# A change to a kernel

A Trainium2 kernel in raw Bass. Each change is traced through the code before it is run; then its result is given, and at the end why.

## The inputs

From the reference program:

~~~python
D_MODEL = 1024
BATCH = 1
SEQ = 512
DEPTH = 2
N_MIXERS = 2
N_NSA_LAYERS = (DEPTH + N_MIXERS - 1) // N_MIXERS
N_SSD_LAYERS = DEPTH // N_MIXERS
NSA_HEADS = 16
NSA_HEAD_DIM = 64
NSA_KV_GROUPS = 4
NSA_HEADS_PER_GROUP = NSA_HEADS // NSA_KV_GROUPS
COMP_BLOCK = 32
COMP_STRIDE = 16
COMP_HIDDEN = 256
SEL_BLOCK = 64
N_SELECT = 16
N_LOCAL_BLOCKS = 2
WINDOW = 512
N_BRANCHES = 3
WIN_Q_BLOCK = 128
SEL_Q_BLOCK = 16
NSA_Q_DIM = NSA_HEADS * NSA_HEAD_DIM
NSA_KV_DIM = NSA_KV_GROUPS * NSA_HEAD_DIM
NSA_PROJ_DIM = NSA_Q_DIM + 2 * N_BRANCHES * NSA_KV_DIM + NSA_HEADS * N_BRANCHES
SSD_EXPAND = 2
SSD_D_INNER = SSD_EXPAND * D_MODEL
SSD_HEAD_DIM = 64
SSD_HEADS = SSD_D_INNER // SSD_HEAD_DIM
SSD_GROUPS = 4
SSD_STATE = 128
SSD_CONV = 4
SSD_CHUNK = 128
SSD_CONV_DIM = SSD_D_INNER + 2 * SSD_GROUPS * SSD_STATE
SSD_PROJ_DIM = SSD_D_INNER + SSD_CONV_DIM + SSD_HEADS
FFN_HIDDEN = 2816
FFN_CONV = 3
RMS_EPS = 1e-6
NEG_INF = -1e30
SEL_FORCE = 1e9
DEPTH_2 = 1
CHUNK = 64
def setup_inputs(seed=0):
    out = dict(first_inputs(seed))
    for name, value in second_inputs(seed + 1).items():
        if name != "x":
            out[name + "_2"] = value
    return out
def setup_inputs(seed=0):
    import zlib
    import numpy as np
    out = dict(_drawn_inputs(seed))
    spreads = {}
    factors = {'ssd_conv_b': 3.601, 'ssd_d': 3.685, 'ada_b_2': 3.679, 'norm_gains_2': 8.0}
    for name, (base, spread) in spreads.items():
        noise = np.random.default_rng([zlib.crc32(name.encode()), seed]).standard_normal(out[name].shape)
        drawn = base * np.exp(spread * noise) if base else spread * noise
        out[name] = __import__('jax').numpy.asarray(drawn.astype(out[name].dtype))
    for name, factor in factors.items():
        out[name] = (out[name] * factor).astype(out[name].dtype)
    return out
~~~

## The kernel

This version passes the check below. Parts that the changes do not touch are left out, as marked.

~~~python
from contextlib import ExitStack
import numpy as np
import concourse.bass as bass
from concourse import mybir
F32 = mybir.dt.float32
F32R = mybir.dt.float32r
ALU = mybir.AluOpType
ACT = mybir.ActivationFunctionType
AX = mybir.AxisListType
P = 128
S = 512
NT = S // P
D = 1024
KD = D // P
# ... lines 15 to 33 left out
HELD = 4
# ... lines 35 to 48 left out
PANELS, PLACE, AT = [], [], {}
# ... lines 50 to 55 left out
SEAMS = ["NSA_OUT", "DOWN1", "SSD_OUT", "DOWN2", "CONV_OUT", "DOWN3"]
# ... lines 57 to 77 left out
def held_panel(name, t):
    return AT[name, t, last_part(name)]
def last_of(name):
    return held_panel(name, TILES[name] - 1)
def cols_of(half):
    return slice(half * S // 2, (half + 1) * S // 2)
# ... lines 84 to 90 left out
EV, MV = {}, {}
# ... lines 92 to 95 left out
MV = {_name: 8 * _n for _n, _name in enumerate(SEAMS)}
HV = {_name: HELD * _n for _n, _name in enumerate(SEAMS)}
RES = {_name: 16 * _n for _n, _name in enumerate(SEAMS)}
# ... lines 99 to 103 left out
HEAD, TAIL = 0, 1
# ... lines 105 to 115 left out
PQ_AT = {n: 7 * k for k, n in enumerate(SQ_AT)}
# ... lines 117 to 139 left out
USERS, TURN_AT, PACK_AT, SCORE_AT = [], {}, {}, {}
# ... lines 141 to 167 left out
        self.eng, self.sem, self.n, self.off = eng, sem, 0, 0
# ... lines 169 to 172 left out
    def wait(self, value=None):
        self.eng.wait_ge(self.sem, self.n + self.off if value is None else value)
def build(nc, w8, w22, xT, params, heads, w_cmp, w_ada, out):
    with ExitStack() as ctx:
        def sem(name):
            return ctx.enter_context(nc.semaphore(name))
        base = [16512]
        def sb(name, shape, dt=F32, at=None):
            size = 4 * int(np.prod(shape[1:]))
            size = (size + 31) // 32 * 32
            if at is None:
                at = base[0]
                base[0] += size
            assert at + size <= 229344, (name, at + size)
            t = nc.alloc_sbuf_tensor_at(name, shape, dt, offset=at)
            where[name] = at
            return t
# ... lines 190 to 197 left out
        tmp = sb("tmp", [P, 2, S])
# ... lines 199 to 204 left out
        gmod = sb("gmod", [P, 4, KD])
        root, rt, eps = small[:, 4:8], small[:, 8:12], small[:, 26:27]
        arena = (base[0] + 511) // 512 * 512
        def at(kb):
            return arena + int(kb * 1024)
        xhi = sb("xhi", [P, KD, S], F32R, at(0))
        xlo = sb("xlo", [P, KD, S], F32R, at(16))
        m_x = sb("m_x", [P, KD, S], F32, at(0))
# ... lines 213 to 221 left out
        WIN = 32
# ... lines 223 to 245 left out
        gt = sb("gt", [P, S], F32, where["tmp"])
        w_gate = sb("w_gate", [P, KD, 64], F32, at(120.25))
        sel2 = sb("sel2", [P, 48], F32, at(122.5))
        hg = sb("hg", [P, 2, 4, 32], F32, where["tmp"] + 2048)
# ... lines 250 to 259 left out
        btoks = [sb("btok0", [P, 4, P], F32, where["tmp"]), sb("btok1", [P, 4, P], F32, at(24))]
# ... lines 261 to 276 left out
        acs = sb("acs", [P, 3, NT, SH], F32, at(122.25))
        gst = sb("gst", [P, 3, 4 * NT], F32, at(124))
        dw = sb("dw", [P, 5, NT, SH], F32, at(102))
        cc = sb("cc", [P, KD, S], F32, at(32))
        cy = sb("cy", [P, KD, S], F32, at(48))
        yc_hi = sb("yc_hi", [P, KD, S], F32R, at(64))
        yc_lo = sb("yc_lo", [P, KD, S], F32R, at(80))
# ... lines 284 to 289 stand in the diff
        stat_ps, bc_ps = bank[5], bank[4]
        s_raw = [sem(f"raw_landed{k}") for k in range(RAWS)]
        s_x = [sem(f"x_tile_landed{k}") for k in range(KD)]
        s_first = sem("first_half_panel_landed")
        s_first_hi = sem("first_half_panel_hi")
        s_first_lo = sem("first_half_panel_lo")
        s_gain = sem("gains_landed")
# ... lines 297 to 300 left out
        s_pe = sem("panels_multiplied")
        s_ev = sem("in_tiles_taken")
        s_m = sem("out_tiles_taken")
# ... lines 304 to 307 left out
        s_h = sem("residual_updated")
        s_hd = sem("residual_updated_by_dve")
# ... lines 310 to 322 left out
        s_add = sem("updates_scaled")
# ... lines 324 to 387 left out
        s_y = sem("y_made")
        s_gq = sem("group_squares_made")
        s_gs = sem("group_sums_made")
        s_gn = sem("group_norm_steps")
        s_gr = sem("group_roots_made")
        s_gb = sem("group_rstd_spread")
        s_yk = sem("y_kept")
# ... lines 395 to 400 stand in the diff
        block = ctx.enter_context(nc.Block())
        def segs(U):
            if U // 2 == 1:
                return xbuf[U][:, :]
            return (ebuf if U // 2 % 2 == 0 and U >= 2 else sqr)[:, U % 2, :]
        def y_bank(G):
            return bank[3 - G % 2]
# ... lines 408 to 421 left out
        def turn_bank_free(eng, n):
            if n >= 2 and USERS[n - 2] == "turn":
                eng.wait_ge(s_tk, turns_to(n - 1))
            elif n >= 2:
                eng.wait_ge(s_csm, USERS[:n - 1].count("score"))
        def gates_of(t):
            at_ = 24 * (t // 4) + 3 * (t % 4)
            return slice(at_, at_ + 13, 12)
# ... lines 430 to 433 left out
        def out_bank(name, t):
            return OUT_BANKS.get(name, (2, 3, 0, 1, 0, 1, 2, 3))[t]
        def in_ring_left(before, name):
            last = {IN_RING[c % 6]: c for c in range(TILES[before])}
            return [[(s_ev, EV[before] + last[out_bank(name, t)] + 1)] for t in range(8)]
        def out_banks_left(name):
            last = {out_bank(name, t): t for t in range(8)}
            return [[(s_m, MV[name] + last[b] + 1)] if b in last else [] for b in IN_RING]
        def stat_bank(q, half):
            return (bank[7], bank[3])[half] if q in ON_PE else stat_ps
        def bc_bank(q):
            return bank[2] if q in ON_PE else bc_ps
        @block.sync
        def _(sp):
            sp.dma_start(par[:, 0:64], params[:, 0:64]).then_inc(s_gain, 16)
            def load(g):
                src, at_, off, nb = PANELS[g]
                if g >= RAWS:
                    sp.wait_ge(s_raw[g % RAWS], 16 * (g // RAWS))
                    sp.wait_ge(s_lo, g - RAWS + 1)
                panel_of = (w8 if src == "w8" else w22)[at_][:, off * P:(off + nb) * P]
                sp.dma_start(raw[g % RAWS][:, 0:nb * P], panel_of).then_inc(s_raw[g % RAWS], 16)
            def load_ada(n):
                if n >= ADA_RING:
                    sp.wait_ge(s_ada_w[n % ADA_RING], 16 * (n // ADA_RING))
                    sp.wait_ge(s_ada_k, n - ADA_RING + 1)
                sp.dma_start(ada_w[:, n % ADA_RING, :], w_ada[n // KD, n % KD])\
                    .then_inc(s_ada_w[n % ADA_RING], 16)
            def load_tokens(j):
                sp.dma_start(h[:, j, :], xT[:, j, :]).then_inc(s_x[j], 16)
            def store_rows(rows, tile, made, n):
                sp.wait_ge(made, 1)
                sp.dma_start(rows.rearrange("c h t -> h c t"), tile[:, :, :]).then_inc(s_stored, 16)
                sp.wait_ge(s_stored, 16 * n)
            def row_of(rows, U):
                return rows[U // 8, 4 * (U % 8):4 * (U % 8) + 4, :].rearrange("h t -> (h t)")\
                    .unsqueeze(0).to_broadcast([P, S])
            def spread_row(U):
                if U >= 4:
                    sp.wait_ge(s_rl, U - 3)
                sp.dma_start(rowb[U % 4][:, :], row_of(cum_rows, U)).then_inc(s_row[U % 4], 16)
            def spread_exp_row(U):
                sp.wait_ge(s_y, U - 3)
                sp.dma_start(xbuf[U % 4][:, :], row_of(exp_rows, U)).then_inc(s_xrow[U % 4], 16)
            def scan_rows(first, last):
                for U in range(first, last):
                    if U < 8 * NT:
                        spread_row(U)
                    if U == 10:
                        sp.wait_ge(s_cv, 40)
                    if U >= 10:
                        spread_exp_row(U - 2)
            sp.dma_start(raw[0][:, 0:D // 2], w8[0][:, 0:D // 2]).then_inc(s_first, 16)
            load_tokens(1)
            sp.dma_start(raw[0][:, D // 2:D], w8[0][:, D // 2:D]).then_inc(s_raw[0], 16)
            for j in (3, 5, 7):
                load_tokens(j)
            for g, j in ((1, 3), (2, 5)):
                sp.wait_ge(s_x[j], 16)
                load(g)
            sp.wait_ge(s_x[KD - 1], 16)
            sp.dma_start(par[:, 64:NPAR], params[:, 64:NPAR]).then_inc(s_in, 16)
            sp.dma_start(pos_t[:, :], params[:, NPAR:NPAR + NPOS]).then_inc(s_in, 16)
            scan_at = START["SSD_OUT"]
            for g in range(RAWS, TOTAL):
                load(g)
                if g == START["SSD_IN"] + 8:
                    sp.wait_ge(s_pe, START["SSD_IN"])
                    sp.dma_start(hpar[:, 0:2, :].rearrange("p a h -> p (a h)"), heads.to_broadcast([P, 2 * SH]))\
# ... lines 503 to 511 left out
                for half, name in enumerate(("DOWN1", "DOWN2")):
                    k = g - START[name] - 7
                    if 0 <= k < 16:
                        sp.wait_ge(s_pe, START[name])
                        for n in (2 * k, 2 * k + 1):
                            load_ada(KD * ADA_HALF * half + n)
            at_ = RES["DOWN3"]
# ... lines 519 to 531 stand in the diff
            chain(pool.memset(small[:, 30:31], 0.0))
            chain(pool.memset(ident[:, :], 0.0))
            chain(pool.memset(ones[:, :], 1.0))
            chain(pool.memset(mbig[:, :], 0.0))
            chain(pool.memset(mcmp[:, :, :], 0.0))
            chain(pool.memset(rowok[:, :], 1.0))
            chain(pool.memset(pcmp[:, :, :, :, :], 0.0))
# ... lines 539 to 552 left out
            def add_update(name, half, js=range(KD)):
                for j in js:
                    pool.wait_ge(s_add, RES[name] + KD * half + j + 1)
                    hs = cols_of(half)
                    pool.tensor_tensor(h[:, j, hs], tmp[:, j % 2, hs], h[:, j, hs], ALU.add).then_inc(s_h, 1)
            pool.wait_ge(s_sq, 1)
            pool.memset(vz[:, :, :, :], 0.0).then_inc(s_vz, 1)
            for name in ("NSA_OUT", "DOWN1"):
                add_update(name, HEAD)
                add_update(name, TAIL)
            def decay_state(G):
# ... lines 564 to 566 left out
                pool.tensor_tensor(state[:, hs, :], state[:, hs, :],
                                   acs[:, 2, c, hs].unsqueeze(2).to_broadcast([P, 8, HD]),
                                   ALU.mult).then_inc(s_sm, 1)
            def decay_x(G):
# ... lines 571 to 574 left out
                pool.tensor_tensor(xdec[:, hs, :], xdt[:, hs, :],
                                   acs[:, 1, c, hs].unsqueeze(2).to_broadcast([P, 4 if c else 8, HD]),
                                   ALU.mult).then_inc(s_xdec, 1)
            pool.wait_ge(s_dec, 1)
            for G in range(4 * NT):
                c, g = G // 4, G % 4
                for U in (2 * G, 2 * G + 1) if c else ():
                    pool.wait_ge(s_xrow[U % 4], 16 * ((U - 8) // 4 + 1))
                    b = xbuf[U % 4][:, :].rearrange("p (a l) -> p a l", a=4)
                    pool.tensor_tensor(b, b, cv[:, 4 + g, c * P:(c + 1) * P].unsqueeze(1).to_broadcast([P, 4, P]),
                                       ALU.mult).then_inc(s_cx, 1)
                if G < 4 * (NT - 1):
                    decay_x(G)
                if 4 <= G - 1 < 4 * (NT - 1):
                    decay_state(G - 1)
# ... lines 590 to 597 stand in the diff
                for t in tiles_of(half):
                    mm = pe.matmul(to[:, t:t + 1], src[:, t * P:(t + 1) * P], ones[:, 0:1],
                                   start=first and t == tiles_of(half)[0], stop=last, skip_group_check=True)
                return mm
            def sums_before(q):
                pe.wait_ge(s_sq, SUMMED[q, None])
# ... lines 604 to 618 left out
            def spread(q, half):
                pe.wait_ge(s_rt, NORM[q, half])
                for t in tiles_of(half):
                    mm = pe.matmul(bc_bank(q)[:, t * P:(t + 1) * P], rt[:, t:t + 1].to_broadcast([P, P]), ident[:, :],
                                   start=True, stop=True)
                mm.then_inc(s_bc, 1)
            def spread_after(q, half, name):
                if half == TAIL:
                    pe.wait_ge(s_add, RES[name] + KD)
# ... lines 628 to 636 left out
            def product(bk, g, kb, k, last, hi, lo, tok=slice(0, S), split=False):
                w = g % SLOTS
                cols = slice(kb * P, (kb + 1) * P)
                pe.matmul(bk[:, tok], whi[w][:, cols], hi[:, k, tok], start=k == 0, stop=False,
                          skip_group_check=split)
                pe.matmul(bk[:, tok], whi[w][:, cols], lo[:, k, tok], start=False, stop=False,
                          skip_group_check=split)
                return pe.matmul(bk[:, tok], wlo[w][:, cols], hi[:, k, tok], start=False, stop=last,
# ... lines 645 to 650 left out
            def project_in(name, q, freed, between=(), in_head=(), third=None):
# ... lines 652 to 658 left out
                def lead(half, tiles, hooks=()):
                    for kb in range(KD):
                        pe.wait_ge(s_xt, XT[name] + KD * half + kb + 1)
                        for t in tiles:
                            if kb == 0 and half == HEAD:
                                tile_free(t)
                            mm = product(in_bank(t), panel(name, t), kb, kb, kb == KD - 1, xhi, xlo, cols_of(half))
                            if half == TAIL and kb == KD - 1:
                                mm.then_inc(s_pe, 1)
# ... lines 668 to 677 left out
                for t in range(first, TILES[name]):
# ... lines 679 to 682 left out
                    if panel(name, t) == DT_PANEL:
                        dt_tile(in_bank(t)).then_inc(s_pe, 1)
# ... lines 685 to 691 left out
                    mm.then_inc(s_pe, 1)
            def project_out(name, hi, lo, q, freed, skip=0, only=None, ada=None, between=(), in_tail=()):
                head, parts = FIRST[name], PARTS[name]
                def bank_of(t):
                    return bank[out_bank(name, t)]
                def tile_free(t):
                    for earlier in range(t):
                        if out_bank(name, earlier) == out_bank(name, t):
                            pe.wait_ge(s_m, MV[name] + earlier + 1)
# ... lines 701 to 703 left out
                def block_of(t, p, kb, tok=slice(0, S)):
                    k = parts[p][0] + kb
                    return product(bank_of(t), panel(name, t, p), kb, k,
                                   k == parts[-1][0] + parts[-1][1] - 1, hi, lo, tok, t >= TILES[name] - HELD)
                def whole_part(t, p):
# ... lines 709 to 716 left out
                    mm.then_inc(s_pe, 1)
                def lead_block(t, p, kb):
# ... lines 719 to 723 left out
                    if kb == parts[p][1] - 1:
                        mm.then_inc(s_pe, 1)
# ... lines 726 to 746 left out
                held = range(TILES[name] - HELD, TILES[name])
# ... lines 748 to 754 left out
                for half in (HEAD, TAIL):
                    for t in held:
# ... lines 757 to 772 left out
                        mm.then_inc(s_half if half == HEAD else s_pe, 1)
# ... lines 774 to 776 left out
            for c in range(3):
# ... lines 778 to 785 left out
                mm.then_inc(s_pe, 1)
            sums_before(Q_NSA_PRE)
            def whole(c, b, halfway=None):
# ... lines 789 to 793 left out
                mm.then_inc(s_pe, 1)
            whole(3, 3, spread)
            pe.wait_ge(s_rb, 1)
            for c in range(V_FIRST, V_FIRST + 4):
# ... lines 798 to 808 left out
                mm.then_inc(s_pe, 1)
            def compress_in(kv):
# ... lines 811 to 814 left out
                for hh in range(2):
                    for m in range(16):
                        at_ = (m % 8) * (WIN + 2) + m // 8
# ... lines 818 to 828 left out
            mm.then_inc(s_pe, 1)
# ... lines 830 to 879 left out
            def turn(s, unit):
                qt, n = step_of(s)[1], TURN_AT[s] + unit
                turn_bank_free(pe, n)
                for k, g in enumerate(turned_units(s)[unit]):
                    pe.wait_ge(s_P, 4 * s + g + 1)
                    for kb in range(qt + 1):
                        at_ = (k * (qt + 1) + kb) * P
# ... lines 887 to 914 left out
            def filler(i):
                for c, kb in FILLER.get(i, ()):
# ... lines 917 to 920 left out
                    if kb == KD - 1:
                        mm.then_inc(s_pe, 1)
# ... lines 923 to 987 left out
            def products_cb(G):
                c, g = G // 4, G % 4
                tok = slice(c * P, (c + 1) * P)
# ... lines 991 to 1101 left out
        def _(act):
            chain = Chain(act, s_act)
            def weight_hi(g):
# ... lines 1105 to 1107 left out
                if g in (GATE_PANEL, DT_PANEL):
                    act.activation(small[:, 14:15], par[:, 0:1], ACT.Copy).then_inc(s_hi, 1)
                    return
                act.wait_ge(s_raw[g % RAWS], 16 * (g // RAWS + 1))
                if g >= SLOTS:
                    act.wait_ge(s_pe, g - SLOTS + 1)
                act.activation(whi[g % SLOTS][:, 0:n], raw[g % RAWS][:, 0:n], ACT.Copy).then_inc(s_hi, 1)
# ... lines 1115 to 1118 left out
            def stats_keep(q):
                act.wait_ge(s_bc, NORM[q, None])
                act.activation(rstd_b[:, :], bc_ps[:, :], ACT.Copy).then_inc(s_rb, 1)
# ... lines 1122 to 1125 left out
            def project_out(name, m, q):
# ... lines 1127 to 1129 left out
                for g in range(START[name], held_panel(name, TILES[name] - HELD)):
                    t, p = PLACE[g]
                    if p == last_part(name):
                        act.wait_ge(s_pe, g + 1)
                        act.activation(m[:, t, :], bank[out_bank(name, t)][:, :], ACT.Copy).then_inc(s_m, 1)
# ... lines 1135 to 1144 left out
            def last_square(name, t, half):
                act.activation(sqr[:, 0, cols_of(half)], bank[out_bank(name, t)][:, cols_of(half)], ACT.Square)\
                    .then_inc(s_last, 1)
            def take_tail(name, m, k):
                t = TILES[name] - HELD + k
                act.wait_ge(s_pe, held_panel(name, t) + 1)
                if k == HELD - 1:
                    last_square(name, t, TAIL)
                take(name, m, t, TAIL).then_inc(s_m, 1)
                if k < HELD - 1:
                    weight_hi(held_panel(name, t) + SLOTS)
            def plain_seam(before, m, q, gain, added):
                def operand(half, js):
                    for j in js:
                        act.wait_ge(s_h, RES[before] + KD * half + j + 1)
# ... lines 1160 to 1177 left out
            def ffn_up(name, layer, hidden_before, q):
                st, ev = START[name], EV[name]
                def first_tap(c):
                    k = layer * 44 + c
                    act.wait_ge(s_ev, ev + c + 1)
                    act.activation(tmp[:, c % 2, :], upad[:, c % 2, 2:2 + S], ACT.Identity,
                                   scale=col("ffn_w", 3 * k + 2), bias=col("ffn_b", k)).then_inc(s_tap, 1)
                def post(c):
                    t = c // 2
                    if c % 2 == 0:
                        act.wait_ge(s_cg, layer * KF + t + 1)
                        act.activation(sg[:, :], tmp[:, 0, :], ACT.Silu).then_inc(s_sg, 1)
                    else:
                        act.wait_ge(s_hid, hidden_before + t + 1)
                        act.activation(hid_hi[:, t, :], hid[:, :], ACT.Copy).then_inc(s_xh, 1)
# ... lines 1193 to 1213 left out
            act.activation(whi[0][:, 0:half], raw[0][:, 0:half], ACT.Copy).then_inc(s_first_hi, 1)
            act.wait_ge(s_gain, 16)
            for j in range(KD):
                act.wait_ge(s_x[j], 16)
                act.activation(xhi[:, j, :], h[:, j, :], ACT.Copy, scale=col("gains", j)).then_inc(s_xh, 1)
                if j == 1:
                    act.wait_ge(s_raw[0], 16)
                    act.activation(whi[0][:, half:D], raw[0][:, half:D], ACT.Copy).then_inc(s_hi, 1)
# ... lines 1222 to 1229 left out
            act.activation(csil[:, 0:1], csil[:, 0:1], ACT.Copy).then_inc(s_csil, 1)
# ... lines 1231 to 1274 left out
            def compressed_exps(t):
                act.wait_ge(s_cd, t + 1)
                p = pcmp[:, t % 2, :, :, 0:NC].rearrange("p a q c -> p (a q) c")
                act.activation(p, p, ACT.Exp, scale=QSCALE).then_inc(s_ce, 1)
            def keep_turned(s):
# ... lines 1280 to 1282 left out
                for u, gs in enumerate(turned_units(s)):
                    at_ = TURN_AT[s] + u
                    act.wait_ge(s_T, turns_to(at_ + 1))
# ... lines 1286 to 1288 left out
                if s % 4 == 0:
                    t, at_ = s // 4, PACK_AT[s // 4]
                    act.wait_ge(s_T, turns_to(at_ + 1))
                    if t >= 2:
                        act.wait_ge(s_pv, 4 * (t - 1))
                    act.activation(ptc[:, t % 2, :, :].rearrange("p a q -> p (a q)"), turn_bank(at_)[:, 0:2 * P],
                                   ACT.Copy).then_inc(s_tk, 1)
# ... lines 1296 to 1320 left out
            def ssd_tap(c):
# ... lines 1322 to 1324 left out
                act.activation(cacc[:, c % 2, :], spad[:, 3:3 + S], ACT.Identity,
                               scale=col("ssd_w", 4 * c + 3), bias=col("ssd_b", c)).then_inc(s_tap, 1)
# ... lines 1327 to 1334 left out
            def softplus(part):
                if part == 0:
# ... lines 1337 to 1339 left out
                    act.activation(dw[:, 1, :, :], dw[:, 1, :, :], ACT.Exp, scale=-1.0).then_inc(s_dta, 1)
                    act.activation(hpar[:, 2, :], hpar[:, 1, :], ACT.Exp).then_inc(s_dta, 1)
                elif part == 2:
                    act.wait_ge(s_dt, 2)
                    act.activation(dw[:, 3, :, :], dw[:, 2, :, :], ACT.Ln).then_inc(s_dta, 1)
            def segment_exps(G):
# ... lines 1346 to 1348 left out
                elif G == 2:
                    act.wait_ge(s_pe, START["SSD_OUT"])
                for U in (2 * G, 2 * G + 1):
# ... lines 1352 to 1354 left out
                    elif G > 3:
                        act.wait_ge(s_y, U - 3)
                    for k in range(4):
                        hd = 4 * (U % 8) + k
                        ins = act.activation(segs(U)[:, k * P:(k + 1) * P], rowb[U % 4][:, k * P:(k + 1) * P],
                                             ACT.Relu, scale=-1.0, bias=acs[:, 0, c, hd:hd + 1])
                    ins.then_inc(s_rl, 1)
                for U in (2 * G, 2 * G + 1):
                    act.wait_ge(s_rl, U + 1)
                    act.activation(segs(U), segs(U), ACT.Exp, scale=-1.0).then_inc(s_ee, 1)
            def keep_b(c):
# ... lines 1366 to 1368 left out
                act.activation(btoks[c % 2][:, :, :].rearrange("p g n -> p (g n)"), bank[1][:, :], ACT.Copy)\
# ... lines 1370 to 1384 left out
            for c in range(1, 41):
# ... lines 1386 to 1392 left out
                elif c == DT_AT:
# ... lines 1394 to 1399 left out
            def decay_x(G):
# ... lines 1401 to 1404 left out
                for hd in range(8 * g, 8 * g + 4):
                    ins = act.activation(xdec[:, hd, :], xdt[:, hd, :], ACT.Copy, scale=acs[:, 1, c, hd:hd + 1])
                ins.then_inc(s_xda, 1)
            def group_square(G):
# ... lines 1409 to 1412 left out
                act.activation(tmp[:, 1, :].rearrange("p (r l) -> p r l", r=4),
                               zb[:, 4 * g:4 * g + 4, c * P:(c + 1) * P], ACT.Square).then_inc(s_gq, 1)
            def group_roots(g):
                act.wait_ge(s_gs, 4 * (NT - 1) + g + 1)
                act.activation(gst[:, 1, 4 * g:4 * g + 4], stat_ps[:, 4 * g:4 * g + 4], ACT.Sqrt,
                               scale=1.0 / (4 * P), bias=eps).then_inc(s_gr, 1)
# ... lines 1419 to 1433 left out
            for j in range(NZ):
# ... lines 1435 to 1443 left out
                act.activation(yhi[:, j, :], zb[:, j, :], ACT.Copy).then_inc(s_xh, 1)
            project_out("SSD_OUT", m_x, Q_SSD_POST)
            plain_seam("SSD_OUT", m_x, Q_SSD_POST, lambda j: col("gains", 48 + j), 3 * (KD - 1))
            ffn_up("UP2", 1, KF + NZ, Q_F2_PRE)
            project_out("DOWN2", m_x, Q_F2_POST)
            def shifted_seam(before, name, m, post, q, shift):
                def squares(half, js):
                    for j in js:
                        act.wait_ge(s_h, RES[before] + KD * half + j + 1)
                        if j >= 2:
                            act.wait_ge(s_pq, PQ_AT[q, half] + j - 1)
                        act.activation(sqr[:, j % 2, cols_of(half)], h[:, j, cols_of(half)], ACT.Square)\
                            .then_inc(s_sa, 1)
                def operand(half, j):
                    act.wait_ge(s_hid, MADE[name] + KD * half + j + 1)
                    act.activation(xhi[:, j, cols_of(half)], tmp[:, j % 2, cols_of(half)], ACT.Identity,
                                   bias=mod[:, shift * KD + j:shift * KD + j + 1]).then_inc(s_xh, 1)
                take_tail(before, m, 0)
                squares(HEAD, (0, 1, 2))
                take_tail(before, m, 1)
                squares(HEAD, (3, 4, 5))
                take_tail(before, m, 2)
                squares(HEAD, (6, 7))
                stats_root(q, HEAD)
                take_tail(before, m, 3)
# ... lines 1469 to 1480 left out
            shifted_seam("DOWN2", "CONV_IN", m_x, Q_F2_POST, Q_CONV_PRE, 0)
            st = START["CONV_IN"]
            for c in range(24):
                weight_hi(st + c + SLOTS)
                if c >= 16:
                    act.wait_ge(s_hid, MADE["CONV_IN"] + 2 * KD + c - 16 + 1)
                    act.activation(yc_hi[:, c - 16, :], cyt[:, c % 2, :], ACT.Copy).then_inc(s_xh, 1)
# ... lines 1488 to 1490 left out
            for c in range(44):
                if c % 2 == 0:
                    act.wait_ge(s_pe, START["UP3"] + c + 1)
                    if c >= 2:
                        act.wait_ge(s_hid, base_t + c // 2)
                    act.activation(sg[:, :], in_bank(c)[:, :], ACT.Silu).then_inc(s_sg, 1)
                    weight_hi(START["UP3"] + c + SLOTS)
                else:
                    weight_hi(START["UP3"] + c + SLOTS)
                    act.wait_ge(s_hid, base_t + c // 2 + 1)
# ... lines 1501 to 1507 stand in the diff
            chain = Chain(dve, s_dve)
            def weight_lo(g):
                if g >= TOTAL:
                    return
                n = PANELS[g][3] * P
                if g in (GATE_PANEL, DT_PANEL):
                    to, gain0 = (w_gate, 0) if g == GATE_PANEL else (w_dt, 32)
                    dve.wait_ge(s_raw[g % RAWS], 16 * (g // RAWS + 1))
                    dve.tensor_tensor(to[:, :, :], raw[g % RAWS][:, 0:n].rearrange("p (k f) -> p k f", k=KD),
                                      par[:, COL["gains"] + gain0:COL["gains"] + gain0 + KD].unsqueeze(2)
                                      .to_broadcast([P, KD, n // KD]), ALU.mult).then_inc(s_lo, 1)
# ... lines 1519 to 1527 left out
            def operand_lo(name, j, gain, half=HEAD, tok=slice(0, S)):
                dve.wait_ge(s_xh, XT[name] + KD * half + j + 1)
                dve.scalar_tensor_tensor(out=xlo[:, j, tok], in0=h[:, j, tok], scalar=gain(j),
                                         in1=xhi[:, j, tok].bitcast(F32), op0=ALU.mult, op1=ALU.subtract)\
                    .then_inc(s_xt, 1)
            def scaled_update(before, m, q, post_gain, half, j):
                if j == 0:
                    dve.wait_ge(s_bc, NORM[q, half])
                if j >= 2:
                    dve.wait_ge(s_h, RES[before] + KD * half + j - 1)
                tok = cols_of(half)
                dve.scalar_tensor_tensor(out=tmp[:, j % 2, tok], in0=m[:, j, tok], scalar=post_gain(j),
                                         in1=bc_ps[:, tok], op0=ALU.mult, op1=ALU.mult).then_inc(s_add, 1)
            def tail_square(before, m, k):
                t = TILES[before] - HELD + k
                dve.wait_ge(s_m, MV[before] + t + 1)
                add_square(m, t, TAIL, k == HELD - 2)
            def square_sums(squared, added, panel_after=None):
                for j in range(1, KD):
# ... lines 1547 to 1550 left out
                    dve.tensor_tensor(ssum[:, :], first, sqr[:, j % 2, :], ALU.add).then_inc(s_pa, 1)
# ... lines 1552 to 1555 left out
            def plain_seam(before, m, q, post_gain, name, pre_gain, squared, added):
                def update(half, j):
                    scaled_update(before, m, q, post_gain, half, j)
                def low(half, j):
                    operand_lo(name, j, pre_gain, half, cols_of(half))
# ... lines 1561 to 1593 left out
            def ada_blocks(half, k):
                for n in range(KD * ADA_HALF * half + 2 * k, KD * ADA_HALF * half + 2 * k + 2):
# ... lines 1596 to 1602 left out
                    else:
                        dve.wait_ge(s_ada_k, n)
                        dve.scalar_tensor_tensor(out=acc, in0=w, scalar=csil[:, kb:kb + 1], in1=acc,
                                                 op0=ALU.mult, op1=ALU.add).then_inc(s_ada_k, 1)
            def keep_modulation(s):
# ... lines 1608 to 1614 left out
                chain(dve.tensor_tensor(half, half, par[:, COL["ada_b"] + 24 * f:COL["ada_b"] + 24 * f + 24], ALU.add))
# ... lines 1616 to 1618 left out
                chain(dve.tensor_scalar(gmod[:, 2 * f, :], md[:, 3 * f + 1, :], 1.0, None, ALU.add))
                chain(dve.tensor_tensor(gmod[:, 2 * f + 1, :], md[:, 3 * f + 2, :], g2[:, 2 * f + 1, :], ALU.mult))
                chain.wait()
                chain(dve.tensor_tensor(gmod[:, 2 * f, :], gmod[:, 2 * f, :], g2[:, 2 * f, :], ALU.mult))
                chain.wait()
            def add_square(m, t, half, last):
                tok = slice(0, S) if half is None else cols_of(half)
                mt = m[:, t, tok]
# ... lines 1627 to 1630 left out
                chain(dve.tensor_tensor(tmp[:, 0, tok], mt, mt, ALU.mult))
                chain.wait()
                ins = dve.tensor_tensor(ssum[:, tok], ssum[:, tok], tmp[:, 0, tok], ALU.add)
# ... lines 1634 to 1637 left out
            def project_out(name, m, q, ada=None):
                for g in range(START[name], held_panel(name, TILES[name] - HELD)):
# ... lines 1640 to 1646 left out
                    if p == last_part(name):
                        dve.wait_ge(s_m, MV[name] + t + 1)
                        add_square(m, t, None, False)
                for k in range(HELD - 1):
                    dve.wait_ge(s_mh, HV[name] + k + 1)
                    add_square(m, TILES[name] - HELD + k, HEAD, k == HELD - 2)
                inverse_root(q, HEAD)
            def ffn_up(name, layer, xt_at, tile_at, q):
# ... lines 1655 to 1660 left out
                def evacuate(c):
                    dve.wait_ge(s_pe, st + c + 1)
                    dve.tensor_tensor(upad[:, c % 2, 2:2 + S], in_bank(c)[:, :], rstd_b[:, :], ALU.mult)\
                        .then_inc(s_ev, 1)
                def convolve(c):
# ... lines 1666 to 1668 left out
                    chain(dve.scalar_tensor_tensor(out=tmp[:, v, :], in0=upad[:, v, 1:1 + S],
                                                   scalar=col("ffn_w", 3 * k + 1),
                                                   in1=tmp[:, v, :], op0=ALU.mult, op1=ALU.add))
                    chain.wait()
                    ins = dve.scalar_tensor_tensor(out=tmp[:, v, :], in0=upad[:, v, 0:S],
# ... lines 1674 to 1679 left out
                    else:
# ... lines 1681 to 1683 left out
                        dve.tensor_tensor(hid[:, :], sg[:, :], tmp[:, 1, :], ALU.mult).then_inc(s_hid, 1)
# ... lines 1685 to 1714 left out
            dve.tensor_tensor(sel2[:, :], ident[:, 0:48], ident[:, 64:112], ALU.add).then_inc(s_sel, 1)
# ... lines 1716 to 1721 left out
            def nsa_take(c, b):
                dve.wait_ge(s_pe, c + 1)
# ... lines 1724 to 1750 left out
            dve.wait_ge(s_pe, GATES)
# ... lines 1752 to 1776 left out
            def masked(s):
# ... lines 1778 to 1780 left out
                for g in range(4):
                    dve.wait_ge(s_S, 4 * s + g + 1)
                    dve.tensor_tensor_reduce(pbuf[:, s % 3, g, 0:n], bank[g][:, 0:n], mbig[:, S - n:S], 1.0,
                                             -3e38, ALU.add, ALU.max, stat[:, b, g:g + 1]).then_inc(s_sc, 1)
                dve.wait_ge(s_sc, 4 * s + 4)
                dve.tensor_scalar(stat[:, b, 4:8], stat[:, b, 0:4], -QSCALE, None, ALU.mult).then_inc(s_nb, 1)
            def scaled(s):
# ... lines 1788 to 1792 left out
                at_ = 24 * (t // 4) + 3 * (t % 4) + 1
# ... lines 1794 to 1801 left out
            def compressed_masked(t):
# ... lines 1803 to 1806 left out
                for a in range(2):
                    dve.tensor_tensor(
                        pcmp[:, b, a, :, 0:NC],
                        turn_bank(SCORE_AT[t] + a)[:, 0:P].rearrange("p (q c) -> p q c", c=32)[:, :, 0:NC],
                        mcmp[:, :, :], ALU.add).then_inc(s_csm, 1)
# ... lines 1812 to 1872 left out
            def ssd_evacuate(c):
                dve.wait_ge(s_pe, st + c + 1)
# ... lines 1875 to 1892 left out
            def softplus(part):
                if part == 0:
                    dve.wait_ge(s_dtp, 1)
                    dve.tensor_tensor(dw[:, 0, :, :], bank[5][:, 0:NT * SH].rearrange("p (t h) -> p t h", t=NT),
                                      hpar[:, 0, :].unsqueeze(1).to_broadcast([P, NT, SH]), ALU.add).then_inc(s_dt, 1)
                elif part == 1:
                    dve.wait_ge(s_dta, 3)
                    dve.tensor_scalar(dw[:, 2, :, :], dw[:, 1, :, :], 1.0, None, ALU.add).then_inc(s_dt, 1)
# ... lines 1901 to 1907 left out
                else:
# ... lines 1909 to 1915 left out
                    dve.tensor_tensor(dw[:, 3, :, :], dw[:, 3, :, :], dw[:, 2, :, :], ALU.add).then_inc(s_dt, 1)
                    dve.wait_ge(s_dt, 5)
                    dve.scalar_tensor_tensor(out=dtk[:, :, 0, :], in0=dw[:, 0, :, :], scalar=0.0, in1=dw[:, 3, :, :],
                                             op0=ALU.max, op1=ALU.add).then_inc(s_dt, 1)
                    dve.tensor_scalar(hpar[:, 3, :], hpar[:, 2, :], -1.0, None, ALU.mult).then_inc(s_dt, 1)
                    dve.wait_ge(s_dt, 7)
                    dve.tensor_tensor(dtk[:, :, 1, :], dtk[:, :, 0, :],
                                      hpar[:, 3, :].unsqueeze(1).to_broadcast([P, NT, SH]), ALU.mult).then_inc(s_dtk, 1)
# ... lines 1924 to 1945 left out
            def gated(G):
                c, g = G // 4, G % 4
                tok = slice(c * P, (c + 1) * P)
# ... lines 1949 to 1955 left out
                dve.tensor_tensor(zb[:, 4 * g:4 * g + 4, tok], zb[:, 4 * g:4 * g + 4, tok],
                                  cv[:, 8 + 4 * g:12 + 4 * g, tok], ALU.mult).then_inc(s_yk, 1)
            def keep_state(G):
# ... lines 1959 to 1964 left out
                else:
                    dve.wait_ge(s_sm, G - 4 + 1)
                    dve.tensor_tensor(state[:, hs, :], state[:, hs, :], pr, ALU.add).then_inc(s_stk, 1)
# ... lines 1968 to 1971 left out
            for c in range(41):
# ... lines 1973 to 1984 left out
                if c == DT_AT:
                    dve.wait_ge(s_pe, st + c + 1)
# ... lines 1987 to 1989 left out
                if c == 40:
                    dve.wait_ge(s_pe, st + c + 1)
# ... lines 1992 to 2050 left out
            project_out("SSD_OUT", m_x, Q_SSD_POST)
            plain_seam("SSD_OUT", m_x, Q_SSD_POST, lambda j: col("gains", 40 + j), "UP2",
# ... lines 2053 to 2056 left out
            project_out("DOWN2", m_x, Q_F2_POST, 1)
            def shifted_seam(before, m, post, post_gain, name, q, f):
# ... lines 2059 to 2061 left out
                def modulate(half, j):
                    tok = cols_of(half)
# ... lines 2064 to 2067 left out
                    dve.scalar_tensor_tensor(out=tmp[:, j % 2, tok], in0=h[:, j, tok], scalar=gmod[:, 2 * f, j:j + 1],
                                             in1=bc_bank(q)[:, tok], op0=ALU.mult, op1=ALU.mult).then_inc(s_hid, 1)
                def low(half, j):
                    tok = cols_of(half)
                    dve.wait_ge(s_xh, XT[name] + KD * half + j + 1)
                    dve.scalar_tensor_tensor(out=xlo[:, j, tok], in0=tmp[:, j % 2, tok],
                                             scalar=mod[:, 24 * f + j:24 * f + j + 1],
                                             in1=xhi[:, j, tok].bitcast(F32), op0=ALU.add, op1=ALU.subtract)\
# ... lines 2076 to 2106 left out
            shifted_seam("DOWN2", m_x, Q_F2_POST, lambda j: col("gains", 56 + j), "CONV_IN", Q_CONV_PRE, 0)
# ... lines 2108 to 2114 left out
            for c in range(24):
                dve.wait_ge(s_pe, st + c + 1)
# ... lines 2117 to 2119 left out
                elif c < 16:
# ... lines 2121 to 2125 left out
                    for tap in (1, 0):
                        chain.wait()
                        chain(dve.scalar_tensor_tensor(out=cy[:, t, :], in0=cpad[:, tap:tap + S],
                                                       scalar=col("cw", 3 * t + tap), in1=cy[:, t, :],
                                                       op0=ALU.mult, op1=ALU.add))
# ... lines 2131 to 2143 left out
            shifted_seam("CONV_OUT", m_conv, Q_CONV_POST, lambda j: gmod[:, 1, j:j + 1], "UP3", Q_F3_PRE, 1)
            st, ev = START["UP3"], EV["UP3"]
            def low3(t):
                dve.wait_ge(s_xh, XT["DOWN3"] + 1 + t)
                dve.tensor_tensor(hid_lo[:, t, :], hid[:, :], hid_hi[:, t, :].bitcast(F32), ALU.subtract)\
                    .then_inc(s_xt, 1)
            for c in range(44):
# ... lines 2151 to 2155 left out
                else:
                    dve.wait_ge(s_pe, st + c + 1)
                    if c > 1:
                        dve.wait_ge(s_xt, XT["DOWN3"] + c // 2)
# ... lines 2160 to 2165 left out
            project_out("DOWN3", m_x, Q_F3_POST)
            for k in range(HELD - 1):
                tail_square("DOWN3", m_x, k)
                for j in ((0, 1, 2), (3, 4, 5), (6, 7))[k]:
                    scaled_update("DOWN3", m_x, Q_F3_POST, lambda j: gmod[:, 3, j:j + 1], HEAD, j)
            inverse_root(Q_F3_POST, TAIL)
# ... lines 2172 to 2188 stand in the diff
        k, f = w.shape
        return w.reshape(k // P, P, f // P, P).transpose(2, 1, 0, 3).reshape(f // P, P, k)
    def narrow(w, width):
        k, f = w.shape
        out = np.zeros((1, P, k // P, P), w.dtype)
        out.reshape(1, P, -1)[0, :, 0:k // P * width].reshape(P, k // P, width)[:, :, 0:f] = (
# ... lines 2195 to 2258 left out
~~~

## The check

Each version is built for the chip and then run in the instruction-level simulator with its race detector on. The run must end, and the outputs must be finite and agree with the reference within bounds. A version can fail by a data race, a semaphore race, a deadlock, NaN or inf, wrong values, a read of memory that it has not written, or a refusal by the build. The simulator fills memory that was never written with NaN and refuses most reads of bytes that still belong to an earlier tile.

## Change 1, to the kernel above

~~~diff
--- before.py
+++ after.py
@@ -284,6 +284,7 @@
         m_conv = sb("m_conv", [P, KD, S], F32, at(96))
         cpad = sb("cpad", [P, UP], F32, at(112))
         cyt = sb("cyt", [P, 2, S], F32, at(115))
+        m_tail = sb("m_tail", [P, KD, S // 2], F32, at(112))
         cum_rows = nc.dram_tensor("cum_rows", (NT, SH, P), F32, kind="Internal").ap()
         exp_rows = nc.dram_tensor("exp_rows", (NT, SH, P), F32, kind="Internal").ap()
         bank = [ctx.enter_context(nc.psum_tensor(f"bank{k}", [P, 512], F32)) for k in range(8)]
@@ -395,6 +396,9 @@
         s_st = sem("state_products")
         s_stk = sem("state_kept")
         s_out = sem("out_stored")
+        s_tq = sem("last_tail_squared")
+        s_mg = sem("last_tail_gained")
+        s_last_m = sem("last_tail_tile_gained")
         def col(name, k=0, rows=P):
             c = COL[name] + k
             return par[0:rows, c:c + 1]
@@ -519,13 +523,13 @@
             for j in range(KD):
                 sp.wait_ge(s_h, at_ + j + 1)
                 sp.dma_start(out[:, j, cols_of(HEAD)], h[:, j, cols_of(HEAD)]).then_inc(s_out, 16)
-            for j in range(KD):
-                if j % 2:
-                    sp.wait_ge(s_hd, j // 2 + 1)
+            for j in range(0, KD, 2):
+                if j % 4:
+                    sp.wait_ge(s_hd, j // 4 + 1)
                 else:
-                    sp.wait_ge(s_h, at_ + KD + j // 2 + 1)
-                sp.dma_start(out[:, j, cols_of(TAIL)], h[:, j, cols_of(TAIL)]).then_inc(s_out, 16)
-            sp.wait_ge(s_out, 16 * 16)
+                    sp.wait_ge(s_h, at_ + KD + j // 4 + 1)
+                sp.dma_start(out[:, j:j + 2, cols_of(TAIL)], h[:, j:j + 2, cols_of(TAIL)]).then_inc(s_out, 16)
+            sp.wait_ge(s_out, 16 * 12)
         @block.gpsimd
         def _(pool):
             chain = Chain(pool, s_pool)
@@ -590,8 +594,16 @@
             for name in ("SSD_OUT", "DOWN2", "CONV_OUT"):
                 add_update(name, HEAD)
                 add_update(name, TAIL)
-            add_update("DOWN3", HEAD)
-            add_update("DOWN3", TAIL, range(0, KD, 2))
+            for j in range(KD - 1):
+                pool.wait_ge(s_m, MV["DOWN3"] + j + 1)
+                pool.tensor_scalar(m_tail[:, j, :], m_x[:, j, cols_of(TAIL)], gmod[:, 3, j:j + 1], None,
+                                   ALU.mult).then_inc(s_mg, 1)
+                if j == KD - 1 - HELD:
+                    add_update("DOWN3", HEAD)
+            for j in range(0, KD, 4):
+                pool.wait_ge(s_add, RES["DOWN3"] + KD + j // 2 + 1)
+                pool.tensor_tensor(h[:, j:j + 2, cols_of(TAIL)], m_tail[:, j:j + 2, :], h[:, j:j + 2, cols_of(TAIL)],
+                                   ALU.add).then_inc(s_h, 1)
         @block.tensor
         def _(pe):
             def token_sums(to, src, half, first, last):
@@ -1501,7 +1513,13 @@
                     act.activation(hid_hi[:, c // 2, :], hid[:, :], ACT.Copy).then_inc(s_xh, 1)
             project_out("DOWN3", m_x, Q_F3_POST)
             for k in range(HELD):
-                take_tail("DOWN3", m_x, k)
+                if k < HELD - 1:
+                    take_tail("DOWN3", m_x, k)
+            t = KD - 1
+            act.wait_ge(s_pe, held_panel("DOWN3", t) + 1)
+            last_square("DOWN3", t, TAIL)
+            act.activation(m_tail[:, t, :], bank[out_bank("DOWN3", t)][:, cols_of(TAIL)], ACT.Copy,
+                           scale=gmod[:, 3, t:t + 1]).then_inc(s_last_m, 1)
             stats_root(Q_F3_POST, TAIL)
         @block.vector
         def _(dve):
@@ -2172,17 +2190,16 @@
             dve.wait_ge(s_bc, NORM[Q_F3_POST, TAIL])
             dve.wait_ge(s_h, RES["DOWN3"] + KD)
             tok = cols_of(TAIL)
-            for j in range(KD):
-                if j >= 2 and j % 2 == 0:
-                    dve.wait_ge(s_h, RES["DOWN3"] + KD + j // 2)
-                elif j >= 2:
-                    dve.wait_ge(s_hd, j // 2)
-                bufs = tmp[:, j % 2, tok]
-                dve.scalar_tensor_tensor(out=bufs, in0=m_x[:, j, tok], scalar=gmod[:, 3, j:j + 1],
-                                         in1=bc_ps[:, tok], op0=ALU.mult, op1=ALU.mult).then_inc(s_add, 1)
-                if j % 2:
-                    dve.wait_ge(s_add, RES["DOWN3"] + KD + j + 1)
-                    dve.tensor_tensor(h[:, j, tok], bufs, h[:, j, tok], ALU.add).then_inc(s_hd, 1)
+            rstd2 = bc_ps[:, tok].unsqueeze(1).to_broadcast([P, 2, S // 2])
+            dve.wait_ge(s_mg, KD - 1)
+            for n, j in enumerate(range(0, KD, 2)):
+                if j == KD - 2:
+                    dve.wait_ge(s_last_m, 1)
+                two = m_tail[:, j:j + 2, :]
+                dve.tensor_tensor(two, two, rstd2, ALU.mult).then_inc(s_add, 1)
+                if j % 4:
+                    dve.wait_ge(s_add, RES["DOWN3"] + KD + n + 1)
+                    dve.tensor_tensor(h[:, j:j + 2, tok], two, h[:, j:j + 2, tok], ALU.add).then_inc(s_hd, 1)
 def pack(inputs):
     v = {k: np.asarray(a) for k, a in inputs.items()}
     def panels(w):
~~~

### Trace

1. The hunks, in order.
   - `m_tail`: new `[P, KD, S // 2]` F32 tile at `at(112)`.
   - Three new semaphores: `s_tq`, `s_mg`, `s_last_m`.
   - Sync: tail stores now move pairs of tiles, and the final wait drops from 16*16 to 16*12.
   - Pool: for seven tiles it writes `m_tail[:, j, :]` from `m_x` and `gmod`, with `add_update("DOWN3", HEAD)` after j = 3, then adds pairs j = 0 and j = 4.
   - ACT: the k = 3 `take_tail` becomes `last_square` plus a scaled copy of tile 7 into `m_tail`.
   - DVE: the eight-step tail becomes four pair products in place in `m_tail`, and two pair adds.

2. Counts on the output side. `RES["DOWN3"]` is 80. HEAD takes `s_add` and `s_h` to 88. The tail products then give `s_add` 89, 90, 91, 92. Pool waits for 80+8+0+1 = 89 at j = 0 and 80+8+2+1 = 91 at j = 4, matching products n = 0 and n = 2. DVE waits for 90 before adding pair 2 and 92 before adding pair 6. Sync waits `s_h` 89 (j = 0), `s_hd` 1 (j = 2), `s_h` 90 (j = 4), `s_hd` 2 (j = 6). There are 8 + 4 = 12 stores, so 192 is right. All the counts agree.

3. Could Pool, DVE and ACT block one another? `MV["DOWN3"]` is 40. Pool waits `s_m` 41 to 44 for j = 0 to 3, then runs the HEAD adds, which need DVE. DVE's `tail_square` waits `s_m` 45, 46, 47, which ACT's `take_tail` for k = 0, 1, 2 supplies. The printed ACT lines do not wait on Pool there. DVE's `scaled_update` waits on HEAD `s_h`, which Pool supplies after j = 3. Pool then passes j = 4, 5, 6 and `s_mg` reaches 7. No cycle appears in the printed lines.

4. Does the removed k = 3 take starve a reader? It lost the `s_m` step to 48 and the write of `m_x[:, 7, TAIL]`. Pool's `range(KD - 1)` stops at 47, as does `tail_square` with `range(HELD - 1)`. The new ACT copy fills `m_tail[:, 7, :]` from the bank, and DVE waits `s_last_m` before the pair 6..7. `last_square` still increments `s_last`. This closes.

5. Operand legality. DVE's `two` is SBUF and `rstd2` is a stepped-zero view of `bc_ps`, so there is one PSUM input only. Pool's new operands `m_x`, `gmod`, `m_tail` and `h` are all SBUF, and the Trainium skill's PSUM page forbids only PSUM to Pool. ACT's copy with a `[P, 1]` scale is an ordinary ACTIVATE. In-place `two` is read and written at the same elements, and the wait on `s_add` precedes DVE's own re-read.

6. Which bytes does `m_tail` take? Its size is 8*256*4 = 8192 bytes, so it occupies `at(112)` to `at(120)`. The printed neighbours there are `cpad` (from 112) and `cyt` (115 to 119). Their last users belong to CONV_IN, which precedes CONV_OUT, UP3 and DOWN3 through PE and ACT. Those two names close.

7. What else is live during DOWN3? `hid_hi[:, t, :]` and `hid_lo[:, t, :]` are written in UP3 at t = c // 2 for c up to 43, so t runs to 21. DOWN3's `product` reads them at every k for every output tile. `sb` charges 4 bytes an element, so each takes 22*512*4 = 45056 bytes, which is 44 KiB, or 88 KiB for both. Their definitions are left out, so can they avoid 112 to 120 at all?

8. UP3's products read `xhi` (0 to 16) and `xlo` (16 to 32) while the hidden tiles are being written, so the pair cannot lie below 32. Between 32 and 112 there are 80 KiB, which holds one 44 KiB tile and not two. The other must lie at 120 or above, or outside the arena.

9. Is there room for that? `sb` runs from 16512 to 229344, which is 212832 bytes or 207.8 KiB. A second tile from 120 reaches 164, leaving about 43.8 KiB for everything live throughout:
   - `h` is 16 KiB.
   - `tmp` is 4 and `sqr` is 4.
   - `raw` has at least three 4 KiB entries, since sync fills panels 0, 1 and 2 at the start: 12.
   - `whi` and `wlo` must hold the four held tiles' panels across the HEAD and TAIL passes, so at least 4 + 4 entries of 4 KiB: 32.

   That is 68 KiB. Even with two slots the sum is 52. The space from 76 to 112 cannot host these, because `yc_lo` and `m_conv` use most of it while weights stream. Placing the second tile among the base allocations fails likewise: the arena is already used to 124, so base has under 84 KiB, and 68 + 44 exceeds it.

10. The hidden operands therefore overlap 112 to 120 somewhere, the natural layout being 32 to 76 and 76 to 120. The exact tile numbers are on unseen lines; the overlap follows from the sums, given the slot inference.

11. Does anything order Pool's writes after PE's last hidden read? At j = 0 Pool does `pool.wait_ge(s_m, MV["DOWN3"] + j + 1)`, which is 41. That value follows ACT's evacuation of output tile 0 only. PE then still has tiles 1 to 7 to multiply, each reading all 22 hidden tiles. Pool's `tensor_scalar` into `m_tail[:, 0, :]` has no `s_pe` wait for the end of DOWN3.

12. A middle trip: j = 3 waits 44, while held tiles 4 to 7 are still to finish. The last trip, j = 6, waits 47, before tile 7's TAIL is known to be done. The only write in `m_tail` that waits for tile 7 is ACT's, through `held_panel("DOWN3", t) + 1`. Engines are independent processors per the Trainium skill's overview page, so Pool's write and PE's reads are unordered.

13. Weighing: counts, legality and liveness close. The early write into `m_tail` over live hidden operands is a write against PE reads with nothing between them. It can also spoil values, but the race detector would meet the unordered accesses first. The forecast is a data race, with remaining doubt because the hidden tiles' offsets are inferred from capacity.

Verdict before the run: it fails with a data race (chance of passing: 22 in 100).

### Result

The version failed with a data race.

~~~text
RaceCondition: Single-core race (core 0)
READ(hid_lo_76) without proper synchronization with prior op WRITE(m_tail_152) which is Pool instruction #145, but this READ is only synchronized with Pool instructions through #144.
Prior Instruction I-1779 :  PL TensorScalarPtr wait:S[out_tiles_taken]>=41 out=[dt.float32@m_tail_152_set:[[2048, 128], [1, 256]]] in=[dt.float32@m_x_74_set+256:[[4096, 128], [1, 256]], dt.float32@gmod_71_set+24:[[32, 128], [1, 1]]] op0=AluOpType.mult reverse0=False op1=AluOpType.bypass reverse1=False apply_transpose=False is_tensor_scalar_addr=False is_scalar_tensor_tensor=False is_tensor_tensor_scan=False negate_second_output=False  update:S[last_tail_gained]++1
Current Instruction I-13056 :  PE Matmult out=[dt.float32@bank3_set:[[512, 128], [1, 512]]] in=[dt.float32r@hid_lo_76_set+9216:[[11264, 128], [1, 512]], dt.float32r@whi3_56_set+512:[[1024, 128], [1, 128]]] start_tensor_calc=False stop_tensor_calc=False tile_size=(128, 128) tile_position=(0, 0) 
~~~

## Trying a fix

Steps 10 to 12 found this fault. The read starts at `hid_lo` element 9216, hidden tile 18 of 512 elements, 36 KiB in. Pool instruction I-1779 writes `m_tail[:, 0, :]` from 112 KiB after waiting only for `out_tiles_taken` 41, so `hid_lo` starts near 76. `m_tail` needs bytes dead throughout DOWN3, such as those of `xlo`.

~~~diff
--- before.py
+++ after.py
@@ -285,5 +285,5 @@
         cpad = sb("cpad", [P, UP], F32, at(112))
         cyt = sb("cyt", [P, 2, S], F32, at(115))
-        m_tail = sb("m_tail", [P, KD, S // 2], F32, at(112))
+        m_tail = sb("m_tail", [P, KD, S // 2], F32, at(16))
         cum_rows = nc.dram_tensor("cum_rows", (NT, SH, P), F32, kind="Internal").ap()
         exp_rows = nc.dram_tensor("exp_rows", (NT, SH, P), F32, kind="Internal").ap()
~~~

`m_tail` now takes 16 to 24, above `m_x` and inside `xlo`, whose last products belong to UP3. Pool's first write waits for `s_m` 41, which follows ACT's wait on DOWN3's first output and thus all UP3 matmuls. Tiles live through UP3 cannot share those bytes. The remaining risk is an unseen tile used there only in DOWN3, or a later fault in the tail. The counts agreed in steps 2 to 4, so passing is likely. Chance of passing: 86 in 100.

The patched version passed the check.

The run confirms that moving `m_tail` to `at(16)` cures the fault, and that no second one was hidden behind it; on a chip the patched version was not run. No wait is added and no part of the change is given up. The likely base of `hid_lo` and the absence of another tile in bytes 16 to 24 KiB during DOWN3 rest on left-out lines; the pass agrees with both.

## Why change 1 failed

The deciding rule comes from the message and the code: where two names used by different engines share bytes, a wait must order the write of one after the last read of the other. The `s_m` wait covers only output tiles already taken, while products of later tiles may still read the hidden tiles.

Before the change the tail products went to `tmp`, which shares no bytes with the hidden operands, and `cpad` and `cyt` were idle long before DOWN3.

A chip could be harmed too (not run): the Trainium skill's overview says engines synchronize only through semaphores, and Pool could replace part of `hid_lo` with gained outputs before PE read it.

The trace in hindsight. The forecast was right. Steps 7 to 11 decided it: a hidden operand must reach into 112 to 120, and the wait at 41 does not cover the hidden reads of later output tiles.

Step 12 is false in "The only write in `m_tail` that waits for tile 7 is ACT's": DVE's in-place product of the last pair, `dve.tensor_tensor(two, two, rstd2, ALU.mult)`, also follows `dve.wait_ge(s_last_m, 1)`.

Steps 7 to 10 rested on the left-out hidden definitions and on guessed slot counts. The message settles the overlap, though not the slot counts, and agrees with the layout 76 to 120 in step 10. The patched version passed with only the address changed, which bears out the counts of steps 2 to 4.

To carry over. When a new buffer is given a fixed address in a shared arena, list every operand still being read there, hidden products included, and check that the writer's wait covers the last such read rather than only the first output tile.
